# A change to a kernel

A Trainium2 kernel in raw Bass. Each change is traced through the code before it is run; then its result is given, and at the end why.

## The inputs

From the reference program:

~~~python
D_MODEL = 1024
BATCH = 1
SEQ = 256
DEPTH = 2
DEC_BATCH = 8
DEC_SEQ = 4
PAST_LEN = 256
PAGE_SIZE = 128
N_HEADS = 8
HEAD_DIM = D_MODEL // N_HEADS
IDX_HEADS = 8
IDX_DIM = 64
IDX_TOPK = 256
IDX_QBLOCK = 64
ATTN_SCALE = HEAD_DIM ** -0.5
ATTN_SPLITS = (N_HEADS * HEAD_DIM,
               2 * N_HEADS * HEAD_DIM,
               3 * N_HEADS * HEAD_DIM,
               3 * N_HEADS * HEAD_DIM + IDX_HEADS * IDX_DIM,
               3 * N_HEADS * HEAD_DIM + IDX_HEADS * IDX_DIM + IDX_DIM)
ATTN_IN = 3 * N_HEADS * HEAD_DIM + IDX_HEADS * IDX_DIM + IDX_DIM + IDX_HEADS
GM_CHUNK = 128
GM_WIDTH = D_MODEL
GM_GROUPS = 8
GM_GROUP_DIM = GM_WIDTH // GM_GROUPS
D_FF = 2816
N_EXPERTS = 8
TOP_K_EXPERTS = 2
D_FF_EXPERT = 3584
N_ATTN_LAYERS = (DEPTH + 1) // 2
N_GMLP_LAYERS = DEPTH // 2
EPS = 1e-6
NEG = -1e30
kernel_name = 'dsa_gmlp_hybrid_step'
~~~

The reference program's inputs, by name, type and shape:

~~~text
x_prompt: float32 [1, 256, 1024]
x_sample: float32 [8, 4, 1024]
cache_k: float32 [1, 20, 128, 8, 128]
cache_v: float32 [1, 20, 128, 8, 128]
cache_kidx: float32 [1, 20, 128, 64]
page_table: int32 [8, 2]
norm_mix: float32 [2, 1024]
norm_ffn: float32 [2, 1024]
attn_w_in: float32 [1, 1024, 3656]
attn_g_q: float32 [1, 128]
attn_g_k: float32 [1, 128]
attn_g_kidx: float32 [1, 64]
attn_w_out: float32 [1, 1024, 1024]
gm_w_in: float32 [1, 1024, 2048]
gm_ln_g: float32 [1, 1024]
gm_ln_b: float32 [1, 1024]
gm_w_s: float32 [1, 8, 128, 128]
gm_b_s: float32 [1, 8, 128]
gm_w_out: float32 [1, 1024, 1024]
ffn_w_gate: float32 [1, 1024, 2816]
ffn_w_up: float32 [1, 1024, 2816]
ffn_w_down: float32 [1, 2816, 1024]
moe_w_router: float32 [1, 1024, 8]
moe_w_gate: float32 [1, 8, 1024, 3584]
moe_w_up: float32 [1, 8, 1024, 3584]
moe_w_down: float32 [1, 8, 3584, 1024]
~~~

## The kernel

This version passes the check below. Parts that the changes do not touch are left out, as marked.

~~~python
import itertools
from contextlib import ExitStack
import concourse.bass as bass
from concourse import mybir
from concourse.alu_op_type import AluOpType as ALU
F32 = mybir.dt.float32
F32R = mybir.dt.float32r
I32 = mybir.dt.int32
ACT = mybir.ActivationFunctionType
AX = mybir.AxisListType
P = 128
D = 1024
# ... lines 13 to 15 left out
NS = NSEQ * TS
T = NP + NS
ROWS = [P, P, NS]
# ... lines 19 to 27 left out
CH = 512
NCH = DFE // CH
SLOT = KD * CH
RING = 7
EPS = 1e-6
NEG = -1e30
MARK = -3e38
# ... lines 35 to 38 left out
FAR = 1000.0
# ... lines 40 to 44 left out
HALF = SLOT // 2
# ... lines 46 to 50 left out
PER_ITEM = len(BODY)
HI = 2 * PER_ITEM
HPRO = 2 * len(PRO)
NH = 3
U0 = 2 * RING
# ... lines 56 to 62 left out
    def ap(self, name):
        return self.banks[self.index[name] % len(self.banks)]
# ... lines 65 to 77 left out
def build(nc, a, out):
# ... lines 79 to 81 left out
    def sb(name, shape, dt=F32, stack=None):
        return (stack or ctx).enter_context(nc.sbuf_tensor(name, shape, dt))
    def both(name, shape, stack=None):
        with ExitStack() as under:
            bits12 = sb(name + "_r", shape, F32R, stack=under)
        return sb(name, shape, stack=stack), bits12
    rings = [both(f"ring{i}", [P, SLOT]) for i in range(RING - 2)]
# ... lines 89 to 98 left out
    rings += [both(f"ring{i}", [P, SLOT]) for i in range(RING - 2, RING)]
    ring, ring_r = zip(*rings)
# ... lines 101 to 107 left out
    hT, hT_r = both("hT", [P, KD, T], trunk)
# ... lines 109 to 114 left out
    hE, hE_r = both("hE", [P, KD, T], under)
    under.close()
    tok = sb("tok", [P, 3, D], stack=early)
# ... lines 118 to 135 left out
    big, big_r = both("big", [P, 6 * CH], early)
# ... lines 137 to 146 left out
    so_sb = sb("so_sb", [P, 2, D], stack=under)
# ... lines 148 to 150 left out
    sb("vh_pad", [P, D // 4], stack=under)
    vh = sb("vh", [P, NV, D], F32R, stack=under)
# ... lines 153 to 168 left out
    hL, hL_r = both("hL", [P, KD, T], dense)
    ffn = ExitStack()
    hh = sb("hh", [P, NFB, T], F32R, stack=ffn)
    hhl, hhl_r = both("hhl", [P, NFB, T], ffn)
# ... lines 173 to 175 left out
    gv = sb("gv", [P, 3, D], stack=gm)
    gu = sb("gu", [P, KD, T], stack=gm)
    lng = sb("lng", [P, D], stack=gm)
    lnb = sb("lnb", [P, D], stack=gm)
# ... lines 180 to 187 left out
    dense.close()
    trunk.close()
    moe = ExitStack()
# ... lines 191 to 198 stand in the diff
    cnt_i = sb("cnt_i", [1, 1], I32, stack=moe)
    pick = sb("pick", [P, 3, P], F32R, stack=moe)
# ... lines 201 to 209 stand in the diff
    wk = sb("wk", [P, 3, 2 * E], stack=route)
    wr = sb("wr", [P, KD, E], stack=route)
    r8 = sb("r8", [P, 3, 8], stack=route)
    l8 = sb("l8", [P, 3, 8], stack=route)
    ex = sb("ex", [P, 3, E], stack=route)
    cden = sb("cden", [P, 3, 4], stack=route)
    pos = sb("pos", [P, 3, E], stack=route)
    cnt = sb("cnt", [P, 8], stack=route)
# ... lines 218 to 223 stand in the diff
    b_full, b_act, b_dve = sem("b_full"), sem("b_act"), sem("b_dve")
    A = Bank(banks[0:6], a_full, {"act": a_act, "dve": a_dve})
    B = Bank(banks[6:8], b_full, {"act": b_act, "dve": b_dve})
    w_in = [sem(f"w_in{i}") for i in range(RING)]
# ... lines 228 to 243 left out
    moe_zero, neg_m1, ex_ok, sel_ok, items_ok = (sem(n) for n in ("moe_zero", "neg_m1", "ex_ok", "sel_ok", "items_ok"))
    d_head, d_tail, p_tail, d_used = (sem(n) for n in ("d_head", "d_tail", "p_tail", "d_used"))
    h_head, h_tail, hh_head, hh_tail = (sem(n) for n in ("h_head", "h_tail", "hh_head", "hh_tail"))
    q_head, q_tail, q_used = sem("q_head"), sem("q_tail"), sem("q_used")
    t_full, pg_full, ga_full, sc_full = (sem(n) for n in ("t_full", "pg_full", "ga_full", "sc_full"))
    ro_full, xgr_ok = sem("ro_full"), sem("xgr_ok")
    heTh_ok, xgh_ok, hoh_ok, yh_ok = (sem(n) for n in ("heTh_ok", "xgh_ok", "hoh_ok", "yh_ok"))
    sg_ok, he_ok, heT_ok, xg_ok, pickT_ok, y_ok, pick_ok, sc_ok = (sem(n) for n in
        ("sg_ok", "he_ok", "heT_ok", "xg_ok", "pickT_ok", "y_ok", "pick_ok", "sc_ok"))
# ... lines 253 to 281 left out
    for half in range(2):
# ... lines 283 to 285 left out
        for half in range(2):
# ... lines 287 to 322 left out
    for half in range(2):
# ... lines 324 to 337 left out
        for half in range(2):
            A.add(("xo", m, half), "act")
    A.add("rt", "dve")
    for m in range(3):
        for half in range(2):
            A.add(("ho", m, half), "dve")
# ... lines 344 to 363 left out
        last = min(4 * i + 3, NFB - 1)
        stream += [(("fg", i), A.full(("fg", last))), (("fu", i), A.full(("fu", last)))]
    for half in range(2):
        for part in range(3):
# ... lines 368 to 373 left out
    slot, arrived_at, per_slot = {}, {}, [0] * RING
    for n, (name, _) in enumerate(stream):
        slot[name] = n % RING
        per_slot[n % RING] += 3 if name == "kiwi" else PAGES * 2 if name[0] in ("kp", "vp") else 1
        arrived_at[name] = (w_in[n % RING], 16 * per_slot[n % RING])
# ... lines 379 to 382 left out
    for half in range(2):
# ... lines 384 to 387 left out
    for half in range(2):
        for part in range(3):
            quarters += [(("fd", half, part), "rows", q) for q in range(min(8, NFB - 8 * part) // 2)]
    for half in range(2):
# ... lines 392 to 410 left out
    def value_page(n, ring=ring):
        return ring[slot["vp", n // 4]][:, D * (n % 4):D * (n % 4) + D]
    def value_heads(n):
        return vh[:, (n + 2) % NV, :]
    def of_pair(g, pg, e, part, bank=None):
# ... lines 416 to 420 left out
    def expert_slot(g):
        return (N0 + g) % RING
    def arrival(i, g):
        s = expert_slot(g)
# ... lines 425 to 430 stand in the diff
        return 2 * BODY.index((kind, c)) + h
    def after_half(i, p):
        return q_used, i * HI + (U0 + HPRO + p + 1)
    SCAT = {place(DOWN, 0) + 2 * k: k for k in range(6)}
    TURN_PICK = place(DOWN, 2)
    ROWS_OF = {place(GATE, 5): 0, place(UP, 5): 1}
# ... lines 437 to 443 stand in the diff
    assert PER_ITEM % RING == 0 and HI % NH == 0
    x_prompt, x_sample = a["x_prompt"][0], a["x_sample"].rearrange("b t d -> (b t) d")
    n_pool = a["cache_k"].shape[1]
# ... lines 447 to 461 left out
    def _(sp):
        sp.dma_start(pt_i[0:1, :], a["page_table"].rearrange("(o b) n -> o (b n)", o=1)).then_inc(pt_in, 16)
        for m in range(1, 3):
            src = x_prompt[P * m:P * m + P, :] if m < 2 else x_sample
            sp.dma_start(xin[0:ROWS[m], m, :], src).then_inc(x_in[m], 16)
        for n, (name, _) in enumerate(stream):
            if n >= RING:
                sp.wait_ge(*stream[n - RING][1])
            if n == 1:
                sp.wait_ge(par_in, 16 * 8)
            if n == 3:
                sp.wait_ge(pt_in, 16)
                for j in range(NSEQ * PAGES):
                    pg = sp.value_load(pt_i[0:1, j:j + 1], min_val=0, max_val=n_pool - 1)
                    sp.dma_start(kip[:, j, 0, :], a["cache_kidx"][0][bass.ds(pg, 1), :, :].rearrange("o s d -> (o s) d"))\
                      .then_inc(kip_in, 16)
            if n == RING - 2:
                sp.wait_ge(*A.full(("is", 5)))
                sp.wait_ge(*A.freed("wrep"))
                sp.wait_ge(*A.freed("isel"))
            s, got = n % RING, w_in[n % RING]
            if name == "qi":
                sp.dma_start(tile_cols(s, CH), cols(w_att, QI0, CH)).then_inc(got, 16)
            elif name == "kiwi":
                t = tile_cols(s, SMALLW)
                sp.dma_start(t[:, :, 0:ID], cols(w_att, KI0, ID)).then_inc(got, 16)
                sp.dma_start(t[:, :, ID:2 * ID], cols(w_att, KI0, ID)).then_inc(got, 16)
                sp.dma_start(t[:, :, 2 * ID:SMALLW], cols(w_att, WI0, IH)).then_inc(got, 16)
            elif name[0] in ("q", "k", "v"):
                c0 = {"q": Q0, "k": K0, "v": V0}[name[0]] + CH * name[1]
                sp.dma_start(tile_cols(s, CH), cols(w_att, c0, CH)).then_inc(got, 16)
            elif name[0] in ("kp", "vp"):
                for j in range(2 * PAGES):
                    pg = sp.value_load(pt_i[0:1, 4 * name[1] + j:4 * name[1] + j + 1], min_val=0, max_val=n_pool - 1)
                    src = cache[name[0]][bass.ds(pg, 1), :, :].rearrange("o s c -> (o s) c")
                    sp.dma_start(ring[s][:, D * j:D * j + D], src).then_inc(got, 16)
            elif name[0] == "wo":
                sp.dma_start(tile_cols(s, CH), cols(w_o, CH * name[1], CH)).then_inc(got, 16)
            elif name[0] in ("fg", "fu"):
                w = w_fg if name[0] == "fg" else w_fu
                width = min(CH, DFF - CH * name[1])
                sp.dma_start(tile_cols(s, width), cols(w, CH * name[1], width)).then_inc(got, 16)
            elif name[0] == "fd":
# ... lines 505 to 507 left out
                sp.dma_start(ring[s][:, 0:k * CH].rearrange("p (k f) -> p k f", k=k),
                             src.rearrange("(k p) f -> p k f", p=P)).then_inc(got, 16)
            elif name[0] in ("gv", "gu"):
                c0 = (D if name[0] == "gv" else 0) + CH * name[1]
                sp.dma_start(tile_cols(s, CH), cols(w_gi, c0, CH)).then_inc(got, 16)
            elif name[0] == "go":
                sp.dma_start(tile_cols(s, CH), cols(w_go, CH * name[1], CH)).then_inc(got, 16)
        def expert_tile(e, g, kind, c):
            s, got = expert_slot(g), w_in[expert_slot(g)]
            if kind != DOWN:
                w = a["moe_w_gate" if kind == GATE else "moe_w_up"][0]
                src = w[bass.ds(e, 1), :, CH * c:CH * c + CH].rearrange("o (k p) f -> p (o k) f", p=P)
                sp.dma_start(tile_cols(s, CH), src).then_inc(got, 16)
            else:
                chunks = a["moe_w_down"][0].rearrange("e (c f) d -> (e c) f d", c=NCH)
                sp.dma_start(ring[s][:].rearrange("p (k f) -> p k f", k=CH // P),
                             chunks[bass.ds(e * NCH + c, 1), :, :].rearrange("o (k p) f -> p (o k) f", p=P))\
                  .then_inc(got, 16)
        for g, (kind, c) in enumerate(PRO + BODY):
# ... lines 527 to 540 stand in the diff
        expert_body(last_item, LAST)
    @block.gpsimd
    def _(pool):
        done = [0]
        def link(ins):
            done[0] += 1
            ins.then_inc(pchain, 1)
            pool.wait_ge(pchain, done[0])
# ... lines 549 to 577 left out
        for part in range(2):
# ... lines 579 to 585 left out
        def tail_of(n):
            pool.wait_ge(d_head, n + 1)
            nc.gpsimd.tensor_tensor(in_tile(n, ring_r), in_tile(n), its_heads(n).bitcast(F32), ALU.subtract)\
# ... lines 589 to 596 left out
        select(sc1[:], ALU.is_ge, NEG, P, [[-1, NP]], 1).then_inc(masked, 1)
        pool.wait_ge(stored, 16 * 9)
        nc.gpsimd.memset(big_r[:, 2 * CH:6 * CH].bitcast(F32), 0.0).then_inc(stat_zero, 1)
# ... lines 600 to 607 stand in the diff
        nonlocal N_STORED
        done = [0]
        def link(ins):
            done[0] += 1
            ins.then_inc(achain, 1)
            act.wait_ge(achain, done[0])
        def copy(dst, src):
            return nc.scalar.activation(dst, src, ACT.Copy)
# ... lines 616 to 620 left out
        def heads_before(stop):
            while split[0] < stop:
# ... lines 623 to 627 left out
                copy(its_heads(n), in_tile(n)).then_inc(d_head, 1)
                split[0] += 1
        def h_heads(ready, seen, src=hL):
            for c in range(KD):
                act.wait_ge(ready, seen + c + 1)
                copy(hT_r[:, c, :], src[:, c, :]).then_inc(h_head, 1)
        start_counters(act, pickT_ok)
# ... lines 635 to 641 left out
        def squares_and_root(n, xt_ready):
# ... lines 643 to 645 left out
            nc.scalar.activation(rt[:], B.ap(("ssq", n))[:, 0:T], ACT.Sqrt, bias=epst[:, 0:1], scale=1.0 / D)\
# ... lines 647 to 652 left out
        def take_qi(p):
            act.wait_ge(*A.full(("qi", p)))
            bank = A.ap(("qi", p))
            for j in range(2):
                h, r = 2 * p + j, slice(ID * j, ID * j + ID)
                copy(qiz[r, h, :], bank[r, 0:T])
                last = copy(qix[r, :, h, :], bank[r, NP:T].rearrange("p (b t) -> p b t", t=TS))
# ... lines 660 to 662 left out
        nc.scalar.activation(rt[:], B.ap(("ssq", 0))[:, 0:T], ACT.Sqrt, bias=epst[:, 0:1], scale=1.0 / D)\
# ... lines 664 to 673 left out
        for q in range(4):
            act.wait_ge(*A.full(("kipt", q)))
            copy(kipT[:, 4 * q:4 * q + 4, :], A.ap(("kipt", q))[:].rearrange("p (a s) -> p a s", a=4)).then_inc(a_act, 1)
        def take_indexer(n):
            if n == 0:
                act.wait_ge(*A.full("kio"))
                kio = A.ap("kio")[:, 0:3 * P].rearrange("p (m d) -> p m d", m=3)
                copy(kitok[:, 0:2, :], kio[:, 0:2, 0:ID])
                copy(kitok[0:NS, 2, :], kio[0:NS, 2, 0:ID]).then_inc(a_act, 1)
# ... lines 683 to 691 left out
        for n in range(17):
# ... lines 693 to 706 left out
            if n == 9:
                act.wait_ge(*A.freed("kio"))
                for m in range(3):
                    store(rows_of(o_ki, m), kitok[0:ROWS[m], m, :])
        heads_before(F0)
        act.wait_ge(*A.full(("v", 2, 1)))
        for half in range(2):
            for m in range(3):
                r = ROWS[m]
                copy(tok[0:r, m, CH * half:CH * half + CH], A.ap(("v", m, half))[0:r, :]).then_inc(a_act, 1)
        act.wait_ge(*A.freed(("v", 2, 1)))
        for m in range(3):
            store(rows_of(o_v, m), tok[0:ROWS[m], m, :])
        for m in range(3):
            for half in range(2):
                act.wait_ge(*A.full(("kt", m, half)))
                r = ROWS[m]
                copy(ktok[0:r, m, CH * half:CH * half + CH], A.ap(("kt", m, half))[0:r, :]).then_inc(a_act, 1)
        act.wait_ge(*A.freed(("kt", 2, 1)))
        for m in range(3):
            store(rows_of(o_k, m), ktok[0:ROWS[m], m, :])
# ... lines 728 to 734 left out
        def take_kt(n):
# ... lines 736 to 738 left out
            copy(KT[:, n % 2, 0:4, :], A.ap(("ktr", n, 0))[:].rearrange("p (h s) -> p h s", h=4)).then_inc(a_act, 1)
        def value_head(n):
# ... lines 741 to 743 left out
            copy(value_heads(n), value_page(n)).then_inc(v_head, 1)
        def take_pair(i):
# ... lines 746 to 748 left out
            copy(so_sb[:, i % 2, 0:CH], A.ap(("ov", i, 0))[:]).then_inc(a_act, 1)
        take_kt(0)
        value_head(0)
        for b in range(NSEQ):
# ... lines 753 to 755 left out
            if 1 <= b <= NU:
# ... lines 757 to 760 left out
                copy(PT[:, u % 2, :], A.ap(("pt", u))[:]).then_inc(a_act, 1)
            if 2 * b + 2 < NPG:
                take_kt(2 * b + 2)
            if 2 <= b <= NU + 1:
# ... lines 765 to 768 left out
                copy(hT[:, hs[0]:hs[0] + nh, P * i:P * i + P],
# ... lines 770 to 772 left out
        copy(stS, B.ap("st")[:]).then_inc(b_act, 1)
        act.wait_ge(*B.full("stn"))
        copy(stN, B.ap("stn")[0:NS, 0:H * NS]).then_inc(b_act, 1)
# ... lines 776 to 780 left out
        for g in range(2):
            bank = A.ap(("spt", g))
            act.wait_ge(*A.full(("spt", g)))
            copy(own[:, P * g:P * g + P], bank[0:NS, 2 * P:3 * P])
            for pg in range(PAGES):
                for e in range(2):
                    last = copy(of_pair(g, pg, e, 0), of_pair(g, pg, e, 0, bank))
# ... lines 788 to 794 left out
        copy(hT[:, :, NP:T], B.ap("so")[:, 0:H * NS].rearrange("p (h q) -> p h q", h=H)).then_inc(b_act, 1)
        def hidden_head(f):
            act.wait_ge(*A.freed(("fu", f)))
            copy(hh[:, f, :], hhl[:, f, :]).then_inc(hh_head, 1)
# ... lines 799 to 815 left out
        act.dma_start(lng[:], a["gm_ln_g"][0:1, :].broadcast_to([P, D])).then_inc(gm_in, 16)
        act.dma_start(lnb[:], a["gm_ln_b"][0:1, :].broadcast_to([P, D])).then_inc(gm_in, 16)
# ... lines 818 to 821 left out
        for half in range(2):
            heads_before(GV0 + QU * half + QU + WD)
            for m in range(3):
                act.wait_ge(*A.full(("gv", m, half)))
                r = ROWS[m]
                nc.scalar.activation(gv[0:r, m, CH * half:CH * half + CH], A.ap(("gv", m, half))[0:r, :], ACT.Gelu)\
                  .then_inc(a_act, 1)
        for q in range(2):
            act.wait_ge(*A.full(("wst", q)))
            copy(wsT[:, 4 * q:4 * q + 4, :], A.ap(("wst", q))[:].rearrange("p (g i) -> p g i", g=4)).then_inc(a_act, 1)
# ... lines 832 to 846 left out
        for m in range(3):
            for half in range(2):
                act.wait_ge(*A.full(("xo", m, half)))
                r = ROWS[m]
                copy(xtok[0:r, m, CH * half:CH * half + CH], A.ap(("xo", m, half))[0:r, :]).then_inc(a_act, 1)
        for m in range(3):
            act.wait_ge(neg_m1, m + 1)
            nc.scalar.activation(ex[0:ROWS[m], m, :], lg[0:ROWS[m], m, 0:E], ACT.Exp,
                                 bias=cden[0:ROWS[m], m, 0:1]).then_inc(ex_ok, 1)
        for m in range(3):
# ... lines 857 to 863 stand in the diff
            copy(xgr[:, CH * half:CH * half + CH], bank[:]).then_inc(xgr_ok, 1)
        def take_gathered(bank, half):
            return copy(xgh[:, 4 * half:4 * half + 4, :], bank[:].rearrange("p (k s) -> p k s", k=4)).then_inc(xgh_ok, 1)
        def head(i, n):
            if n % 2 == 0:
                act.wait_ge(*arrival(i, n // 2))
            if n >= NH:
                act.wait_ge(q_used, i * HI + (U0 + n - NH + 1))
            copy(hi_buf(n), half_of(n // 2, n % 2)).then_inc(q_head, 1)
        def silu(i, c):
            nc.scalar.activation(he[:], banks[c % NCH % 2][:], ACT.Silu).then_inc(sg_ok, 1)
        def take_heT(i, c):
            act.wait_ge(t_full, i * NCH + (c + 1))
            copy(heTh[:], banks[6][:]).then_inc(heTh_ok, 1)
# ... lines 878 to 883 stand in the diff
            act.wait_ge(ga_full, half + 1)
            take_gathered(banks[6 + half], half)
        for n in range(NH, HPRO + 3):
            head(0, n)
            if n == HPRO:
                act.wait_ge(q_used, U0 + 2)
# ... lines 890 to 892 left out
        def act_body(i, tiles):
            halves = 2 * len(tiles)
            last = tiles is LAST
            for p in range(3, halves if last else halves + 3):
# ... lines 897 to 905 left out
                if p == TURN_PICK + 2:
                    act.wait_ge(pg_full, i + 1)
                    act.wait_ge(sc_full, i * 6 + 6)
                    copy(pickT[:, 0:T], banks[7][:, 0:T]).then_inc(pickT_ok, 1)
# ... lines 910 to 919 left out
            for half in range(2):
                copy(ysbh[:, CH * half:CH * half + CH], banks[4 + half][:]).then_inc(yh_ok, 1)
# ... lines 922 to 924 left out
        for m in range(3):
            act.wait_ge(sc_ok, last_item * 6 + (2 * m + 14))
            store(rows_of(o_y, m), xtok[0:ROWS[m], m, :])
        act.wait_ge(stored, 16 * N_STORED)
    @block.vector
    def _(dve):
        v = nc.vector
        done = [0]
        def link(ins):
            done[0] += 1
            ins.then_inc(chain, 1)
            dve.wait_ge(chain, done[0])
        split, turned = [VQ0], [KD]
        def tails_before(stop):
            while split[0] < stop:
                n = split[0]
                dve.wait_ge(d_head, n + 1)
                v.tensor_tensor(in_tile(n, ring_r), in_tile(n), its_heads(n).bitcast(F32), ALU.subtract)\
# ... lines 943 to 948 left out
        def norm(n, xt_ready, dst=None):
# ... lines 950 to 954 left out
            for c in range(KD):
                v.scalar_tensor_tensor(out=(hT if dst is None else dst)[:, c, :], in0=xT[:, c, :],
                                       scalar=gT[:, 8 * n + c:8 * n + c + 1],
                                       in1=rt[:], op0=ALU.mult, op1=ALU.mult).then_inc(h_ready, 1)
                if dst is hL and c >= 1:
# ... lines 960 to 966 stand in the diff
            dve.wait_ge(*A.full(("xt", c)))
            if c == 0:
                dve.wait_ge(*A.freed("par"))
            v.tensor_scalar(hE[:, c, :], A.ap(("xt", c))[:, 0:T], gT[:, c:c + 1], None, ALU.mult).then_inc(hg_ready, 1)
            v.tensor_copy(xT[:, c, :], A.ap(("xt", c))[:, 0:T]).then_inc(a_dve, 1)
# ... lines 972 to 980 left out
        def take_qi(p):
# ... lines 982 to 987 left out
            last.then_inc(a_dve, 1)
# ... lines 989 to 999 left out
        v.scalar_tensor_tensor(out=kiT[:], in0=A.ap("ki")[:, 0:T], scalar=gT[:, 34:35], in1=rt[:],
                               op0=ALU.mult, op1=ALU.mult).then_inc(a_dve, 1)
        dve.wait_ge(*A.full("wi"))
        v.tensor_scalar(wi[:], A.ap("wi")[:, 0:2 * IH].rearrange("p (m h) -> p m h", m=2), IH ** -0.5, None, ALU.mult)
        v.tensor_scalar(wiT[:], A.ap("wi")[0:IH, 64:64 + NS], IH ** -0.5, None, ALU.mult).then_inc(a_dve, 1)
# ... lines 1005 to 1010 left out
        v.tensor_tensor(selw[:, 1, :], selm[:, 1, :], A.ap("wrep")[:, 0:NS], ALU.mult).then_inc(a_dve, 1)
        def take_sample_scores():
            dve.wait_ge(*A.full("isel"))
            v.tensor_copy(scs[:], A.ap("isel")[0:NS, 0:WS]).then_inc(a_dve, 1)
# ... lines 1015 to 1038 left out
        def rounds():
            for r in range(TOPK_S // 8 + 1):
                last = r == TOPK_S // 8
                link(v.max(m8[0:NS, :], scs[:]))
                if last:
                    link(v.memset(m8[0:NS, 1:8], MARK))
                link(v.match_replace(scs[:], m8[0:NS, :], scs[:], MARK))
                yield
            dve.wait_ge(masked, 1)
            for scx in (sc0, sc1):
                for r in range(TOPK_P // 8):
                    link(v.max(m8[:], scx[:]))
                    link(v.match_replace(scx[:], m8[:], scx[:], MARK))
# ... lines 1052 to 1064 left out
        for n in range(16):
# ... lines 1066 to 1068 left out
            v.scalar_tensor_tensor(out=dst[:, n % 8, :], in0=A.ap(("qk", n))[:, 0:T], scalar=gT[:, g:g + 1],
                                   in1=rt2[:, n % 2, :], op0=ALU.mult, op1=ALU.mult).then_inc(a_dve, 1)
# ... lines 1071 to 1082 left out
        def softmax_in(u, rows, nh, w, bank, mask):
# ... lines 1084 to 1086 left out
            v.tensor_tensor(half, bank[0:rows, 0:nh * w].rearrange("p (h w) -> p h w", h=nh),
                            mask.unsqueeze(1).broadcast_to([rows, nh, w]), ALU.add).then_inc(a_dve, 1)
# ... lines 1089 to 1099 left out
        def take_kt(n):
# ... lines 1101 to 1103 left out
            v.tensor_copy(KT[:, n % 2, 4:8, :], A.ap(("ktr", n, 1))[:].rearrange("p (h s) -> p h s", h=4))\
             .then_inc(a_dve, 1)
# ... lines 1106 to 1109 left out
        def take_pair(i):
# ... lines 1111 to 1113 left out
            v.tensor_copy(so_sb[:, i % 2, CH:D], A.ap(("ov", i, 1))[:]).then_inc(a_dve, 1)
# ... lines 1115 to 1129 left out
        v.tensor_copy(maddr[:], A.ap("mrep")[:, 0:PAST + NS]).then_inc(a_dve, 1)
# ... lines 1131 to 1141 left out
        for g in range(2):
# ... lines 1143 to 1147 left out
            last.then_inc(a_dve, 1)
# ... lines 1149 to 1153 left out
        def residual(name, m):
            dve.wait_ge(*A.full((name, m)))
            v.tensor_tensor(xT[:, m, :], xT[:, m, :], A.ap((name, m))[:, 0:T], ALU.add).then_inc(a_dve, 1)
# ... lines 1157 to 1165 left out
        for f in range(NFB):
# ... lines 1167 to 1169 left out
            v.tensor_tensor(hhl[:, f, :], sg[:, f % 2, :], A.ap(("fu", f))[:, 0:T], ALU.mult).then_inc(a_dve, 1)
# ... lines 1171 to 1181 left out
        for m in range(3):
            if m:
                tails_before(GU0 + WD + m)
            r = ROWS[m]
# ... lines 1186 to 1192 left out
        v.tensor_copy(wst4[:], A.ap("wsr")[0:NS, 0:8 * TS].rearrange("p (g i) -> p g i", g=8)).then_inc(a_dve, 1)
# ... lines 1194 to 1203 left out
        for m in range(3):
            r = ROWS[m]
# ... lines 1206 to 1211 left out
        for g in range(8):
# ... lines 1213 to 1217 left out
            v.tensor_tensor(hL[:, g, NP:T].rearrange("p (b i) -> p b i", i=TS),
                            bank[:, NP:T].rearrange("p (b i) -> p b i", i=TS),
                            bsb[:, g, 0:TS].unsqueeze(1).broadcast_to([P, NSEQ, TS]), ALU.add).then_inc(a_dve, 1)
# ... lines 1221 to 1230 left out
        dve.wait_ge(moe_zero, 1)
        dve.wait_ge(*A.full("rt"))
        v.tensor_copy(lg[:, 0:2, 0:E], A.ap("rt")[:, 0:2 * E].rearrange("p (m e) -> p m e", m=2))
        v.tensor_copy(lg[0:NS, 2, 0:E], A.ap("rt")[0:NS, 2 * E:3 * E]).then_inc(a_dve, 1)
        dve.wait_ge(*A.freed("rt"))
        for m in range(3):
            r = ROWS[m]
            link(v.max(r8[0:r, m, :], lg[0:r, m, 0:E]))
            v.tensor_scalar(cden[0:r, m, 0:1], r8[0:r, m, 0:1], -1.0, None, ALU.mult).then_inc(neg_m1, 1)
            link(v.tensor_copy(l8[0:r, m, 0:2], r8[0:r, m, 0:2]))
            link(v.match_replace(wk[0:r, m, :], l8[0:r, m, :], lg[0:r, m, :], MARK))
# ... lines 1242 to 1244 left out
        def minus(dst, src, head):
            return v.tensor_tensor(dst, src, head.bitcast(F32), ALU.subtract)
        for m in range(3):
# ... lines 1248 to 1254 stand in the diff
            link(v.tensor_tensor(ex[0:r, m, :], ex[0:r, m, :], sel[0:r, m, :], ALU.mult))
            link(v.tensor_reduce(cden[0:r, m, 1:2], ex[0:r, m, :], AX.X, ALU.add))
            link(v.reciprocal(cden[0:r, m, 2:3], cden[0:r, m, 1:2]))
            for blk in range(MAXBLK):
                last = v.tensor_scalar(comb[0:r, m, 1 + E * blk:1 + E * blk + E], ex[0:r, m, :], cden[0:r, m, 2:3], None, ALU.mult)
# ... lines 1260 to 1263 left out
        v.tensor_copy(pos[0:NS, 2, :], A.ap("pos")[0:NS, 2 * E:3 * E]).then_inc(a_dve, 1)
        dve.wait_ge(*A.freed("pos"))
        for m in range(3):
            r = ROWS[m]
            link(v.scalar_tensor_tensor(out=pos[0:r, m, :], in0=pos[0:r, m, :], scalar=FAR, in1=sel[0:r, m, :],
                                        op0=ALU.add, op1=ALU.mult))
            for blk in range(MAXBLK):
                last = v.tensor_scalar(slot_of[0:r, m, E * blk:E * blk + E], pos[0:r, m, :], -FAR - P * blk, None, ALU.add)
            link(last)
        link(v.tensor_reduce(r8[0:1, 0, 0:1], cnt[0:1, 0:E], AX.X, ALU.max))
        link(v.tensor_scalar(r8[0:1, 0, 1:2], r8[0:1, 0, 0:1], float(P), float(E), ALU.is_gt, ALU.mult))
# ... lines 1275 to 1283 stand in the diff
        picks(0).then_inc(pick_ok, 1)
        dve.wait_ge(items_ok, 1)
        last_item = dve.value_load(cnt_i[0:1, 0:1], min_val=E - 1, max_val=ITEMS - 1)
        def add_back(i, k, bank):
            m, half = k // 2, k % 2
            dve.wait_ge(sc_full, i * 6 + (k + 1))
            x = xtok[0:ROWS[m], m, CH * half:CH * half + CH]
            v.scalar_tensor_tensor(out=x, in0=bank[0:ROWS[m], :], scalar=comb[0:ROWS[m], m, bass.ds(i, 1)],
# ... lines 1292 to 1298 stand in the diff
            minus(xgl[:, part, :], bank[:].rearrange("p (k s) -> p k s", k=4), xgh[:, part, :]).then_inc(xg_ok, 1)
        def hidden(i, c):
            dve.wait_ge(sg_ok, i * NCH + (c + 1))
            v.tensor_tensor(he[:], he[:], banks[2 + c % NCH % 2][:], ALU.mult).then_inc(he_ok, 1)
        def heT_tails(i, c):
            dve.wait_ge(heTh_ok, i * NCH + (c + 1))
            minus(heTl[:], banks[6][:], heTh[:]).then_inc(heT_ok, 1)
# ... lines 1306 to 1311 stand in the diff
        hidden(0, 0)
        def dve_body(i, tiles):
            halves = 2 * len(tiles)
# ... lines 1315 to 1331 left out
            for half in range(2):
                part = slice(CH * half, CH * half + CH)
                dve.wait_ge(yh_ok, i * 2 + (half + 1))
                minus(ysbl[:, part], banks[4 + half][:], ysbh[:, part]).then_inc(y_ok, 1)
# ... lines 1336 to 1342 left out
    def _(pe):
        mm = nc.tensor.matmul
# ... lines 1345 to 1347 left out
        def ssq(n):
# ... lines 1349 to 1351 left out
            for c in range(KD):
                last = mm(B.ap(("ssq", n))[:, 0:T], ones[:], hT[:, c, :], start=(c == 0), stop=(c == KD - 1))
            last.then_inc(b_full, 1)
        def project(group, tile, col, ready, rhs=hT, k=KD, width=P, ncols=T):
            A.room(pe, group)
            for c in range(k):
                if ready is not None:
                    pe.wait_ge(ready[0], ready[1] + c)
                last = mm(A.ap(group)[0:width, 0:ncols], tile[:, c, col:col + width], rhs[:, c, 0:ncols],
                          start=(c == 0), stop=(c == k - 1))
            last.then_inc(a_full, 1)
        def three(out, w_h, w_l, x_h, x_l, start, stop, weights_stay=True):
            def product(w, x, **flags):
                return mm(out, w, x, **flags) if weights_stay else mm(out, x, w, **flags)
            product(w_h, x_h, start=start, stop=False)
            read = product(w_h, x_l, start=False, stop=False)
            return read, product(w_l, x_h, start=False, stop=stop)
        def project_split(group, n, tails, ready=None):
            A.room(pe, group)
            pe.wait_ge(*its_tails_ready(n))
            w_h, w_l = its_heads(n), in_tile(n, ring_r)
            for c in range(KD):
                if ready is not None:
                    pe.wait_ge(h_tail, ready + c)
                read, last = three(A.ap(group)[:, 0:T], w_h[:, c, :], w_l[:, c, :], hT_r[:, c, :],
# ... lines 1377 to 1379 left out
        def to_tokens(group, src, m, half, ready):
            A.room(pe, group)
            pe.wait_ge(*ready)
            r = ROWS[m]
# ... lines 1384 to 1386 left out
        def project_tokens_split(name, half, n0, tails, seen=None):
            for m in range(3):
                A.room(pe, (name, m, half))
            for q in range(QU):
# ... lines 1391 to 1393 left out
                w_h, w_l = its_heads(n0 + q), in_tile(n0 + q, ring_r)
                for m in range(3):
                    tokens = slice(P * m, P * m + ROWS[m])
                    for j in range(2):
                        c = 2 * q + j
                        read, last = three(A.ap((name, m, half))[0:ROWS[m], :], w_h[:, j, :], w_l[:, j, :],
# ... lines 1400 to 1404 left out
        start_counters(pe, q_used)
# ... lines 1406 to 1410 left out
        for c in range(KD):
            A.room(pe, ("xt", c))
            for m in range(3):
                r = ROWS[m]
# ... lines 1415 to 1417 left out
        for p in range(4):
            project(("qi", p), w3("qi"), P * p, (hg_ready, 1) if p == 0 else None, hE)
            if p == 1:
                B.room(pe, ("ssq", 0))
                pe.wait_ge(sq_dve, 1)
                mm(B.ap(("ssq", 0))[:, 0:T], ones[:], hT[:, 0, :], start=True, stop=True).then_inc(b_full, 1)
# ... lines 1424 to 1427 left out
        for m in range(2):
            for c in range(KD):
                mm(A.ap("wi")[:, IH * m:IH * m + IH], hE[:, c, P * m:P * m + P], kw[:, c, 2 * ID:SMALLW],
                   start=(c == 0), stop=(c == KD - 1))
        for c in range(KD):
            last = mm(A.ap("wi")[0:IH, 64:64 + NS], kw[:, c, 2 * ID:SMALLW], hE[:, c, NP:T],
# ... lines 1434 to 1437 left out
        mm(B.ap("kissq")[:, 0:T], ident[:], kieps[:], start=True, stop=False)
        pe.wait_ge(kisq_ok, 1)
        mm(B.ap("kissq")[:, 0:T], ones[:], kisq[:], start=False, stop=True).then_inc(b_full, 1)
# ... lines 1441 to 1450 left out
        mm(A.ap("wrep")[:, 0:NS], rep8[:], wiT[:], start=True, stop=True).then_inc(a_full, 1)
# ... lines 1452 to 1490 left out
        def head_ssq(n):
            B.room(pe, ("qkn", n))
            pe.wait_ge(qsq, n + 1)
            mm(B.ap(("qkn", n))[:, 0:T], ones[:], sq2[:, n % 2, :], start=True, stop=True).then_inc(b_full, 1)
# ... lines 1495 to 1500 left out
        for half in range(2):
# ... lines 1502 to 1565 left out
        mm(A.ap("mrep")[:, 0:PAST + NS], rep32[:], madd_s[:], start=True, stop=True).then_inc(a_full, 1)
# ... lines 1567 to 1582 left out
        def values_of_pair(i):
# ... lines 1584 to 1586 left out
            for n in range(4 * i, 4 * i + 4):
                pe.wait_ge(v_tail, n + 1)
                left = stat[:, n % 2, n // 2, :]
                for half in range(2):
                    part = slice(CH * half, CH * half + CH)
                    read = mm(outs[half], left, value_heads(n)[:, part], start=(n == 4 * i), stop=False)
                read.then_inc(v_used, 1)
                for half in range(2):
                    part = slice(CH * half, CH * half + CH)
                    last = mm(outs[half], left, value_page(n, ring_r)[:, part], start=False, stop=(n == 4 * i + 3))
                    if n == 4 * i + 3:
                        last.then_inc(a_full, 1)
        def heads_of_pair(i):
            pe.wait_ge(*A.freed(("ov", i, 0)))
            pe.wait_ge(*A.freed(("ov", i, 1)))
            for h in range(H):
                c0 = NS * h + 2 * TS * i
                last = mm(so[:, c0:c0 + 2 * TS], so_sb[:, i % 2, P * h:P * h + P], pair_sel[:, h, :],
# ... lines 1605 to 1607 left out
        for h in range(H):
            mm(so[:, NS * h:NS * h + NS], tok[0:NS, 2, P * h:P * h + P], own[:, NS * h:NS * h + NS],
# ... lines 1610 to 1626 left out
        for half in range(2):
            for m in range(4):
                A.room(pe, ("fd", 4 * half + m))
            for part in range(3):
                for q in range(min(8, NFB - 8 * part) // 2):
                    pe.wait_ge(*its_tails_ready(n))
                    w_h, w_l = its_heads(n), in_tile(n, ring_r)
                    for j in range(2):
# ... lines 1635 to 1637 left out
                        for m in range(4):
                            cols_ = slice(P * m, P * m + P)
                            read, last = three(A.ap(("fd", 4 * half + m))[:, 0:T], w_h[:, j, cols_], w_l[:, j, cols_],
# ... lines 1641 to 1648 left out
        for half in range(2):
# ... lines 1650 to 1656 left out
        for c in range(KD):
            project_split(("gu", c), GU0 + c, hL_r)
            if c == 1:
                A.room(pe, "wsr")
                pe.wait_ge(ws_ok, 1)
                mm(A.ap("wsr")[0:NS, 0:8 * TS], rep4[:], wsT[0:TS, :, 0:TS], start=True, stop=True).then_inc(a_full, 1)
        pe.wait_ge(ln_ok, 4)
        pe.wait_ge(wsS_ok, 1)
        for g in range(8):
            A.room(pe, ("mix", g))
            for m in range(3):
                r = ROWS[m]
                mat = wsT[:, g, :] if m < 2 else wsS[:, g, :]
                last = mm(A.ap(("mix", g))[:, P * m:P * m + r], gv[0:r, m, P * g:P * g + P], mat, start=True, stop=True)
# ... lines 1671 to 1680 left out
        for m in range(3):
            r = ROWS[m]
            for c in range(KD):
                last = mm(A.ap("rt")[0:r, E * m:E * m + E], hT[:, c, P * m:P * m + r], wr[:, c, :],
                          start=(c == 0), stop=(c == KD - 1))
        last.then_inc(a_full, 1)
        for m in range(3):
            for half in range(2):
                to_tokens(("ho", m, half), hT, m, half, (h_ready, 4 * KD))
        A.room(pe, "pos")
        pe.wait_ge(sel_ok, 1)
        for m in range(4):
            r = ROWS[m] if m < 3 else P
            parts = list(range(min(m, 2) + 1)) if m < 3 else [0, 1, 2]
            for k in parts:
                kr = ROWS[k]
                left = upper[0:kr, 0:r] if k == m else ones[0:kr, 0:r]
                last = mm(A.ap("pos")[0:r, E * m:E * m + E], left, sel[0:kr, k, :], start=(k == 0), stop=(k == parts[-1]))
# ... lines 1699 to 1708 stand in the diff
            for j in range(4):
                c = 4 * half + j
                last = tr(bank[:, P * j:P * j + P], xgr[:, P * c:P * c + P], ident[:])
            last.then_inc(ga_full, 1)
        def scatter(k, bank):
            m, half = k // 2, k % 2
            part, left = slice(CH * half, CH * half + CH), pickT[:, P * m:P * m + P]
            mm(bank[:], left, ysbh[:, part], start=True, stop=False)
# ... lines 1717 to 1724 stand in the diff
                    k, part = 4 * h + j, slice(CH * j, CH * j + CH)
                    mm(bank, xgh[:, k, :], w_h[:, part], start=(k == 0), stop=False)
                    mm(bank, xgh[:, k, :], w_l[:, part], start=False, stop=False)
                    last = mm(bank, xgl[:, k, :], w_h[:, part], start=False, stop=(k == KD - 1))
            else:
                for j in range(2):
                    left = slice(P * (2 * h + j), P * (2 * h + j) + P)
                    first, final = c == 0 and h == 0 and j == 0, c == NCH - 1 and h == 1 and j == 1
                    for k in range(2):
                        part = slice(1024 * j + CH * k, 1024 * j + CH * k + CH)
                        bank = banks[4 + k][:]
                        mm(bank, heTh[:, left], w_h[:, part], start=first, stop=False)
                        mm(bank, heTh[:, left], w_l[:, part], start=False, stop=False)
                        last = mm(bank, heTl[:, left], w_h[:, part], start=False, stop=final)
            last.then_inc(q_used, 1)
# ... lines 1740 to 1744 left out
        pe.wait_ge(*A.freed(("ho", 2, 1)))
        pe.wait_ge(pick_ok, 1)
        pe.wait_ge(*B.freed(("ssq", 3)))
        for half in range(2):
            gather_rows(half, banks[6 + half])
        for half in range(2):
            turn_rows(half + 1, half, banks[6 + half])
        pe.wait_ge(moe_zero, 1)
# ... lines 1753 to 1758 left out
        def pe_body(i, tiles):
            last = tiles is LAST
            for p in range(2 * len(tiles)):
                kind, c = tiles[p // 2]
                if p % 2 == 0:
# ... lines 1764 to 1771 left out
                    if kind == DOWN:
                        pe.wait_ge(heT_ok, i * NCH + (c + 1))
                        if c == 0:
                            pe.wait_ge(y_ok, i * 2 + 2)
# ... lines 1776 to 1778 left out
                if p in SCAT:
                    k = SCAT[p]
                    if k == 0:
                        pe.wait_ge(pickT_ok, i + 1)
                    pe.wait_ge(sc_ok, i * 6 + (k + 6))
                    scatter(k, banks[7])
                if p == TURN_PICK:
                    pe.wait_ge(sc_ok, i * 6 + 12)
                    for m in range(3):
                        r = ROWS[m]
                        piece = tr(banks[7][:, P * m:P * m + r], pick[0:r, m, :].bitcast(F32), ident[0:r, 0:r])
                    piece.then_inc(pg_full, 1)
                if p in ROWS_OF and not last:
                    half = ROWS_OF[p]
                    if half == 0:
                        pe.wait_ge(pick_ok, i + 2)
                        pe.wait_ge(pickT_ok, i + 2)
# ... lines 1796 to 1804 left out
        pe.wait_ge(y_ok, last_item * 2 + 4)
        pe.wait_ge(pickT_ok, last_item + 2)
# ... lines 1807 to 1814 left out
OUTS = {
    "y_prompt": (1, NP, D), "y_sample": (NSEQ, TS, D),
    "k_prompt": (1, NP // P, P, H, HD), "v_prompt": (1, NP // P, P, H, HD), "kidx_prompt": (1, NP // P, P, ID),
    "k_sample": (1, NSEQ, TS, H, HD), "v_sample": (1, NSEQ, TS, H, HD), "kidx_sample": (1, NSEQ, TS, ID),
    "gm_v_sample": (1, NSEQ, TS, D),
}
def kernel(**inputs):
# ... lines 1822 to 1828 stand in the diff
        arrays[f"in_{name}"] = x
        ins[name] = nc.dram_tensor(f"in_{name}", x.shape, mybir.dt.from_np(x.dtype), kind="ExternalInput").ap()
    for name, shape in OUTS.items():
# ... lines 1832 to 1836 left out
~~~

## The check

Each version is built for the chip and then run in the instruction-level simulator with its race detector on. The run must end, and the outputs must be finite and agree with the reference within bounds. A version can fail by a data race, a semaphore race, a deadlock, NaN or inf, wrong values, a read of memory that it has not written, or a refusal by the build. The simulator fills memory that was never written with NaN and refuses most reads of bytes that still belong to an earlier tile. The race detector takes semaphore waits and drains, with what follows from them, as order. Queue order serves between TensorE's matmuls and transposes, except in the row-tile case below; on another engine it does not order a compute instruction's write after an earlier compute instruction's read, whatever the distance. It also counts as data races, when nothing orders them, two engines on one PSUM bank and 32-partition quadrant, reads included; two matmuls from different row tiles of one tiling mode into one bank and quadrant; and two Pool instructions in which different Q7 cores both read or both write the same 16 partitions, the cores being counted from each operand's start partition. A wait on an engine's compute instruction covers its earlier compute instructions. Most reads of SBUF or PSUM bytes last written under another tensor's name are refused, padding included.

## Change 1, to the kernel above

~~~diff
--- before.py
+++ after.py
@@ -191,8 +191,7 @@
     wqh = sb("wqh", [P, NH, HALF], F32R, stack=moe)
     assert NH * HALF >= 2 * KD * T + 1024
     xtok = sb("xtok", [P, 3, D], stack=moe)
-    htokh = sb("htokh", [P, 3, D], F32R, stack=moe)
-    htokl = sb("htokl", [P, 3, D], F32R, stack=moe)
+    htok = sb("htok", [P, 5, D], F32R, stack=moe)
     sel = sb("sel", [P, 3, E], stack=moe)
     slot_of = sb("slot_of", [P, 3, ITEMS + 1], stack=moe)
     comb = sb("comb", [P, 3, ITEMS + 1], stack=moe)
@@ -201,9 +200,8 @@
     pickT = sb("pickT", [P, 3 * P], F32R, stack=moe)
     xgh = sb("xgh", [P, KD, P], F32R, stack=moe)
     xgl = sb("xgl", [P, KD, P], F32R, stack=moe)
-    xgr = sb("xgr", [P, D], stack=moe)
     ysbh = sb("ysbh", [P, D], F32R, stack=moe)
-    ysbl = sb("ysbl", [P, D], F32R, stack=moe)
+    xgr, ysbl = both("ysbl", [P, D], moe)
     heTh = sb("heTh", [P, CH], F32R, stack=moe)
     route = ExitStack()
     lg = sb("lg", [P, 3, 2 * E], stack=route)
@@ -218,6 +216,7 @@
     route.close()
     heTl = sb("heTl", [P, CH], F32R, stack=moe)
     he = sb("he", [P, CH], stack=moe)
+    wql = sb("wql", [P, NH, HALF], F32R, stack=moe)
     moe.close()
     banks = [ctx.enter_context(nc.psum_tensor(f"bank{i}", [P, 512], F32)) for i in range(8)]
     a_full, a_act, a_dve = sem("a_full"), sem("a_act"), sem("a_dve")
@@ -425,6 +424,12 @@
         return w_in[s], i * (16 * PER_ITEM // RING) + 16 * (base_count[s] + g // RING + 1)
     def hi_buf(n):
         return wqh[:, n % NH, :]
+    def lo_buf(n):
+        return wql[:, n % NH, :]
+    def token_rows(m, low):
+        if m < 2:
+            return htok[:, 2 * low + m, :]
+        return htok[NS * low:NS * low + NS, 4, :]
     def half_of(g, h, ring=ring):
         return ring[expert_slot(g)][:, HALF * h:HALF * h + HALF]
     def place(kind, c, h=1):
@@ -437,7 +442,7 @@
     TAKE_ROWS = {place(DOWN, 4): 0, place(GATE, 6): 1}
     TURN_ROWS = {place(DOWN, 4): 0, place(GATE, 6): 1}
     TAKE = {place(DOWN, 5): 0, place(GATE, NCH, 0): 1}
-    BASE = {q_used: U0, pickT_ok: 1, y_ok: 2, sc_ok: 6}
+    BASE = {q_used: U0, q_tail: U0, pickT_ok: 1, y_ok: 1, sc_ok: 6}
     def start_counters(engine, *sems):
         for s in sems:
             engine.sem_inc(s, BASE[s])
@@ -527,14 +532,14 @@
             if g < RING:
                 sp.wait_ge(*stream[N0 + g - RING][1])
             else:
-                sp.wait_ge(q_used, U0 + 2 * (g - RING + 1))
+                sp.wait_ge(q_tail, U0 + 2 * (g - RING + 1))
             expert_tile(c // NCH, g, kind, c % NCH)
         sp.wait_ge(items_ok, 1)
         last_item = sp.value_load(cnt_i[0:1, 0:1], min_val=E - 1, max_val=ITEMS - 1)
         def expert_body(i, tiles):
             for t, (kind, c) in enumerate(tiles):
                 g = len(PRO) + t
-                sp.wait_ge(q_used, i * HI + (U0 + 2 * (g - RING + 1)))
+                sp.wait_ge(q_tail, i * HI + (U0 + 2 * (g - RING + 1)))
                 expert_tile((i + c // NCH) % E, g, kind, c % NCH)
         with sp.Fori(1, last_item) as i:
             expert_body(i, BODY)
@@ -600,8 +605,10 @@
         pool.wait_ge(*A.freed(("wst", 1)))
         select(wsT[:], ALU.is_ge, 0.0, 0, [[0, 8], [1, P]], -1).then_inc(ws_ok, 1)
         pool.wait_ge(*A.freed(("go", KD - 1)))
-        for t, v in ((slot_of, -FAR), (comb, 0.0), (lg, MARK), (l8, MARK), (pickT, 0.0), (ysbh, 0.0), (ysbl, 0.0)):
+        for t, v in ((slot_of, -FAR), (comb, 0.0), (lg, MARK), (l8, MARK), (pickT, 0.0), (ysbh, 0.0)):
             last = nc.gpsimd.memset(t[:] if t.dtype == F32 else t[:].bitcast(F32), v)
+        link(last)
+        last = nc.gpsimd.memset(htok[2 * NS:P, 4, :].bitcast(F32), 0.0)
         last.then_inc(moe_zero, 1)
     @block.scalar
     def _(act):
@@ -857,7 +864,7 @@
             for half in range(2):
                 act.wait_ge(*A.full(("ho", m, half)))
                 r = ROWS[m]
-                copy(htokh[0:r, m, CH * half:CH * half + CH], A.ap(("ho", m, half))[0:r, :]).then_inc(hoh_ok, 1)
+                copy(token_rows(m, 0)[:, CH * half:CH * half + CH], A.ap(("ho", m, half))[0:r, :]).then_inc(hoh_ok, 1)
         GA_BANK = [banks[7], banks[1]]
         def take_rows(n, bank, half):
             act.wait_ge(ro_full, n)
@@ -878,6 +885,7 @@
         act.wait_ge(*A.freed("pos"))
         for n in range(NH):
             head(0, n)
+        act.wait_ge(moe_zero, 1)
         for half in range(2):
             take_rows(half + 1, banks[6 + half], half)
         for half in range(2):
@@ -960,7 +968,7 @@
                     h_tail_of(c - 1)
             if dst is hL:
                 h_tail_of(KD - 1)
-        start_counters(dve, sc_ok, y_ok)
+        start_counters(dve, sc_ok, y_ok, q_tail)
         dve.wait_ge(*A.full("par"))
         v.tensor_copy(gT[:], A.ap("par")[:, 0:35]).then_inc(a_dve, 1)
         for c in range(KD):
@@ -1248,7 +1256,7 @@
             for half in range(2):
                 r, part = ROWS[m], slice(CH * half, CH * half + CH)
                 dve.wait_ge(hoh_ok, 2 * m + half + 1)
-                minus(htokl[0:r, m, part], A.ap(("ho", m, half))[0:r, :], htokh[0:r, m, part]).then_inc(a_dve, 1)
+                minus(token_rows(m, 1)[:, part], A.ap(("ho", m, half))[0:r, :], token_rows(m, 0)[:, part]).then_inc(a_dve, 1)
         dve.wait_ge(ex_ok, 3)
         for m in range(3):
             r = ROWS[m]
@@ -1275,9 +1283,10 @@
         link(v.tensor_scalar(r8[0:1, 0, 2:3], r8[0:1, 0, 0:1], float(2 * P), float(E), ALU.is_gt, ALU.mult))
         link(v.tensor_tensor(r8[0:1, 0, 3:4], r8[0:1, 0, 1:2], r8[0:1, 0, 2:3], ALU.add))
         v.tensor_scalar(cnt_i[0:1, 0:1], r8[0:1, 0, 3:4], float(E - 1), None, ALU.add).then_inc(items_ok, 1)
+        link(v.tensor_copy(slot_of[NS:2 * NS, 2, :], slot_of[0:NS, 2, :]))
         def picks(item):
             for m in range(3):
-                r = ROWS[m]
+                r = P
                 last = v.tensor_scalar(pick[0:r, m, :], iota[0:r, :], slot_of[0:r, m, bass.ds(item, 1)], None,
                                        ALU.is_equal)
             return last
@@ -1292,7 +1301,7 @@
                                    in1=x, op0=ALU.mult, op1=ALU.add).then_inc(sc_ok, 1)
         def tail(i, n):
             dve.wait_ge(q_head, i * HI + (n + 1))
-            minus(half_of(n // 2, n % 2, ring_r), half_of(n // 2, n % 2), hi_buf(n)).then_inc(q_tail, 1)
+            minus(lo_buf(n), half_of(n // 2, n % 2), hi_buf(n)).then_inc(q_tail, 1)
         def gathered_tails(bank, half, n):
             dve.wait_ge(xgh_ok, n)
             part = slice(4 * half, 4 * half + 4)
@@ -1306,6 +1315,7 @@
         tail(0, 0)
         for half in range(2):
             gathered_tails(banks[6 + half], half, half + 1)
+        v.memset(ysbl[:].bitcast(F32), 0.0).then_inc(y_ok, 1)
         for n in range(1, HPRO + 3):
             tail(0, n)
         dve.wait_ge(q_used, U0 + HPRO)
@@ -1699,10 +1709,10 @@
         last.then_inc(a_full, 1)
         def gather_rows(half, bank):
             part = slice(CH * half, CH * half + CH)
-            for m in range(3):
-                r = ROWS[m]
-                mm(bank[:], pick[0:r, m, :], htokh[0:r, m, part], start=(m == 0), stop=False)
-                last = mm(bank[:], pick[0:r, m, :], htokl[0:r, m, part], start=False, stop=(m == 2))
+            for m in range(2):
+                for low in range(2):
+                    mm(bank[:], pick[:, m, :], token_rows(m, low)[:, part], start=(m == 0 and low == 0), stop=False)
+            last = mm(bank[:], pick[:, 2, :], htok[:, 4, part], start=False, stop=True)
             last.then_inc(ro_full, 1)
         def turn_rows(n, half, bank):
             pe.wait_ge(xgr_ok, n)
@@ -1717,8 +1727,8 @@
             mm(bank[:], left, ysbl[:, part], start=False, stop=True).then_inc(sc_full, 1)
         def half_tile(i, n, kind, c):
             h = n % 2
-            pe.wait_ge(q_tail, i * HI + (n + 1))
-            w_h, w_l = hi_buf(n), half_of(n // 2, h, ring_r)
+            pe.wait_ge(q_tail, i * HI + (U0 + n + 1))
+            w_h, w_l = hi_buf(n), lo_buf(n)
             if kind != DOWN:
                 bank = banks[2 * kind + c % NCH % 2][:]
                 for j in range(4):
@@ -1822,7 +1832,8 @@
     import numpy as np
     import concourse.bacc as bacc
     from concourse.bass_utils import run_bass_kernel_spmd
-    nc = bacc.Bacc("TRN2", target_bir_lowering=False, num_devices=1)
+    nc = bacc.Bacc("TRN2", target_bir_lowering=False, num_devices=1,
+                   dynamic_dma_scratch_size=1024)
     arrays, ins, outs = {}, {}, {}
     for name in INS:
         x = np.ascontiguousarray(inputs[name])
~~~

### Trace

1. The hunks in order.
 - Allocation: `htokh`/`htokl` become `htok` [P,5,D]. `xgr` and `ysbl` share bytes through `both("ysbl", …)`. `wql` [P,NH,HALF] is added after `he`.
 - Helpers: `lo_buf` and `token_rows`. `BASE` gains `q_tail: U0`, and `y_ok` goes from 2 to 1.
 - SP: the ring refill waits on `q_tail` instead of `q_used`.
 - Pool: the `ysbl` memset goes; a link and a memset of `htok[2*NS:P, 4, :]` come before `moe_zero`.
 - ACT: `ho` heads go to `token_rows(m, 0)`; there is a `moe_zero` wait before `take_rows`.
 - DVE: `q_tail` start count, tails into `token_rows(m, 1)`, a copy inside `slot_of`, picks over 128 rows, `tail` into `lo_buf`, a `ysbl` memset with `y_ok`.
 - PE: five gather products, `q_tail` wait with U0, `w_l` from `lo_buf`.
 - Builder: `dynamic_dma_scratch_size=1024`.

2. Space, in bytes per partition. SLOT = 8*512 words = 16384 B, so seven rings take 114688. The moe tensors: `wqh` 3*2048*4 = 24576, `xtok` 12288, `htok` 20480, `pick` and `pickT` 3072, `xgh`/`xgl`/`ysbh`/`ysbl` 16384, `heTh`/`heTl`/`he` 6144, `wql` 24576. The sum is 222208. The Trainium skill gives 224 KiB active and a 16 KiB descriptor scratch by default; with 1024 the room is 228352, leaving 6144 for `sel`, `slot_of`, `comb`, `cnt_i` (about 0.8 KiB if ITEMS is 24) and the permanent constants. Before, the moe path came to 205824 of about 212,800, leaving about 7,000. The margin shrinks by 1024 B. The constants stand in omitted lines; four 512 B squares and small vectors would fit. A residual risk stays, and no printed line shows an overflow.

3. Does `wql` cover live route tensors? `route.close()` precedes `heTl`. The route total is about 1.1 KB (`lg` 192, `wk` 192, `wr` 256, the rest smaller). `heTl` alone is 2048 and `he` another 2048, so `wql` starts beyond them. No overlap.

4. Shared `xgr`/`ysbl`. `both` returns F32 `ysbl` as `xgr` and F32R `ysbl_r` as `ysbl`. First trip: ACT writes `xgr` halves, PE transposes them and increments `ga_full`; ACT waits `ga_full` 1 and 2, then `xgh_ok`; DVE waits `xgh_ok` 1 and 2 in `gathered_tails`, and only then does `v.memset(ysbl…)`. All PE reads of `xgr` precede it. `y_ok` is 1 from the start plus 1 from the memset, equal to `i * 2 + 2` at i = 0, so the first scatter reads zeros written under `ysbl_r`.

5. Middle trip: could `take_rows` overwrite `ysbl` that a scatter still reads? Scatters sit at `place(DOWN, 0) + 2 * k`, k up to 5, five tiles later. The order of BODY is omitted; with gate, up, down interleaved, DOWN 0 is tile 2, the last scatter tile 7, and `ROWS_OF` starts at GATE 5, tile 12. `act.wait_ge(ro_full, n)` then covers every earlier PE instruction, scatters included. At the end of the trip DVE writes `ysbl` after `yh_ok`, which ACT gives after its own `take_gathered` wait on `ga_full`. Both directions have a chain.

6. Last trip: `if p in ROWS_OF and not last` suppresses new rows on PE, and the final scatter waits `y_ok` at `last_item * 2 + 4`: 2 at the outset plus two per item. The count agrees.

7. Ring refill. U0 = 14, HI = 42. For g = 7 SP waits `q_tail` ≥ 16: two tails, those of tile 0. `tail` waits `q_head`, so the ACT read of the half is finished as well. PE now takes both parts from `wqh` and `wql`, so no PE read of the ring needs covering. For i = 1, g = 2 the value is 42 + 14 − 8 = 48, hence 34 tails: global tile 23 reuses tile 16, whose halves 32 and 33 end at count 34. Correct.

8. Reuse of `wql`. Tail 3 writes slot 0, which PE half 0 read. ACT `head(0, 3)` waits `q_used` ≥ 15, which is PE half 0 complete, then raises `q_head`; DVE waits 4 on it. Since HI % 3 == 0 the slots persist across items. PE waits U0 + n + 1, matching the base that DVE adds.

9. The fifth row of `htok`. NS = 32: heads on partitions 0–31, tails on 32–63, zeros on 64–127. The tail subtract takes PSUM rows 0–31 and SBUF rows 0–31, one PSUM input only, and writes at partition 32, a quadrant start. Every byte of row 4 therefore has a writer under `htok`. PE's own `moe_zero` wait stands after `gather_rows`; is the zeroing ordered? DVE waits `moe_zero` before taking `rt`, and PE waits `pick_ok` from DVE later, so yes.

10. The Pool memset starts at partition 64, so its cores differ from those of the memsets starting at 0. `link(last)` waits for the last of them, and that covers the earlier ones. Pool also waited `A.freed(("go", KD - 1))`, a DVE release after the gating work. `moe_zero` follows the final memset, so it covers all.

11. Picks over 128 rows. `slot_of` is wholly set to -FAR by Pool; rows 0–31 of m = 2 are finished by `link(last)`; the copy to rows 32–63 is itself linked before `picks(0)`. Rows 64–127 stay at −1000, matching no nonnegative `iota`. Product 2 thus adds head and tail under one selection, and zero times zero elsewhere. The transpose still uses `pick[0:r, …]` with r = 32, so the scatter sees each token once.

12. Gather flags: start only on m = 0, low = 0; stop on the fifth product; same bank. ACT's extra `moe_zero` wait depends on Pool, which needs only earlier `go` residuals. No cycle: half 0 on PE needs tail 0, issued before `gathered_tails`, and later heads need PE progress and the arrival of their tile.

13. Early tiles under the moved addresses: the `rt` wait on DVE covers earlier PE reads and `q_head` covers earlier ACT work before `wql` is written. The loads of `wr` and the gMLP store stand in omitted lines.

14. Weighing: the riskiest new access is the DVE write to `ysbl` over `xgr`; the `xgh_ok` and `yh_ok` waits close it. Space and hidden early-tile overlaps remain possible but unshown. The forecast is a pass.

Verdict before the run: it passes the check (chance of passing: 77 in 100).

### Result

The version passed the check. It also gave the right result on a Trainium2 chip.

## Why change 1 passed

A near version read memory that it had not written, or went out of bounds:

~~~text
RuntimeError: Attempt to read data for sbuf tensor ysbl_r (id: 106) accessed memory that's potentially conflicting with
  - ysbl (line 83, 
~~~

From that version to this one:

~~~diff
--- before.py
+++ after.py
@@ -443,5 +443,5 @@
     TURN_ROWS = {place(DOWN, 4): 0, place(GATE, 6): 1}
     TAKE = {place(DOWN, 5): 0, place(GATE, NCH, 0): 1}
-    BASE = {q_used: U0, q_tail: U0, pickT_ok: 1, y_ok: 2, sc_ok: 6}
+    BASE = {q_used: U0, q_tail: U0, pickT_ok: 1, y_ok: 1, sc_ok: 6}
     def start_counters(engine, *sems):
         for s in sems:
@@ -606,5 +606,5 @@
         select(wsT[:], ALU.is_ge, 0.0, 0, [[0, 8], [1, P]], -1).then_inc(ws_ok, 1)
         pool.wait_ge(*A.freed(("go", KD - 1)))
-        for t, v in ((slot_of, -FAR), (comb, 0.0), (lg, MARK), (l8, MARK), (pickT, 0.0), (ysbh, 0.0), (ysbl, 0.0)):
+        for t, v in ((slot_of, -FAR), (comb, 0.0), (lg, MARK), (l8, MARK), (pickT, 0.0), (ysbh, 0.0)):
             last = nc.gpsimd.memset(t[:] if t.dtype == F32 else t[:].bitcast(F32), v)
         link(last)
@@ -1316,4 +1316,5 @@
         for half in range(2):
             gathered_tails(banks[6 + half], half, half + 1)
+        v.memset(ysbl[:].bitcast(F32), 0.0).then_inc(y_ok, 1)
         for n in range(1, HPRO + 3):
             tail(0, n)
~~~

The easiest place to break was the storage that `xgr` now shares with `ysbl`. The line `xgr, ysbl = both("ysbl", [P, D], moe)` gives one set of bytes two names: `ysbl` for `xgr`, and `ysbl_r` for the scatter's operand.

The first item's scatters run before any real result exists, so they need finite values last written under `ysbl_r`. The line `v.memset(ysbl[:].bitcast(F32), 0.0).then_inc(y_ok, 1)` supplies them. It stands after both `gathered_tails` calls, so `xgh_ok`, and behind it `ga_full`, puts it after PE's transposes of `xgr`. With `y_ok: 1` in `BASE`, PE's wait for 2 at `DOWN` 0 cannot pass before the memset.

The near version zeroed `ysbl` in the Pool loop, before ACT wrote `xgr`, and began `y_ok` at 2. The bytes were then last written under `ysbl`. The message refuses a read of `ysbl_r` that conflicts with `ysbl`; likely this is the first item's `mm(bank[:], left, ysbl[:, part], ...)`. The deciding rule is the check's refusal of bytes last written under another name, and the message shows it.

`pickT` is zero for that item, so finite leftovers would probably have added nothing on a chip (not run).

The trace in hindsight. The forecast was right. Step 4 decided it: it ordered the `ysbl` memset after the `xgr` reads and counted `y_ok` as 1 plus 1. Step 6 confirms the end: 2 + 2 * (`last_item` + 1) equals `last_item * 2 + 4`.

One figure in step 2 is too high by the printed shapes: "about 0.8 KiB". With ITEMS at 24, `sel` 96, `slot_of` 300, `comb` 300 and `cnt_i` 4 make 700 B, about 0.7 KiB unpadded. The 222208 B sum and the 6144 B of room recount correctly.

Step 2's constants, step 5's order of BODY, step 11's `iota` and step 13 rested on left-out lines. The build and run settle the space doubt and show no early-tile overlap.

To carry over. When two tensors of different names come to share bytes, check that every read, the first item's dummy read included, finds its bytes last written under its own name, and that the semaphore's starting count makes the reader wait for that write.
